# A change to a kernel

A Trainium2 kernel in raw Bass. Each change is traced through the code before it is run; then its result is given, and at the end why.

## The inputs

From the reference program:

~~~python
D_MODEL = 2048
BATCH = 1
SEQ = 256
DEPTH = 2
N_MIXERS = 2
GRID_W = 64
NORM_EPS = 1e-6
MLSTM_HEADS = 4
MLSTM_V_DIM = D_MODEL // MLSTM_HEADS
MLSTM_QK_DIM = MLSTM_V_DIM // 2
MLSTM_CHUNK = 128
MLSTM_F_BIAS_LO = 3.0
MLSTM_F_BIAS_HI = 6.0
MLSTM_IN = 2 * MLSTM_HEADS * MLSTM_QK_DIM + 2 * MLSTM_HEADS * MLSTM_V_DIM + 4 * MLSTM_HEADS
ATTN_HEAD_DIM = 128
ATTN_Q_HEADS = D_MODEL // ATTN_HEAD_DIM
ATTN_KV_HEADS = 4
ATTN_GROUPS = ATTN_Q_HEADS // ATTN_KV_HEADS
ATTN_Q_BLOCK = 128
ROPE_THETA = 10000.0
ATTN_IN = (ATTN_Q_HEADS + 2 * ATTN_KV_HEADS) * ATTN_HEAD_DIM
PEER_HEADS = 8
PEER_N_KEYS = 128
PEER_EXPERTS = PEER_N_KEYS ** 2
PEER_TOPK = 16
PEER_QUERY_DIM = 256
PEER_HALF = PEER_QUERY_DIM // 2
PEER_TOKEN_BLOCK = 128
PEER_V_SCALE = PEER_HEADS ** -0.5
kernel_name = "hybrid_mlstm_axialgqa_peer_encoder"
_drawn_inputs = setup_inputs
def setup_inputs(seed: int = 0) -> dict:
    key = jax.random.key(seed)
    ks = jax.random.split(key, 17)
    n_a = (DEPTH + N_MIXERS - 1) // N_MIXERS
    n_b = DEPTH // N_MIXERS
    f32 = jnp.float32
    nrm = lambda k, shape, scale: jax.random.normal(k, shape, f32) * scale
    gain = lambda k, shape: 1.0 + 0.05 * jax.random.normal(k, shape, f32)
    nq = ATTN_Q_HEADS * ATTN_HEAD_DIM
    f_bias = jnp.linspace(MLSTM_F_BIAS_LO, MLSTM_F_BIAS_HI, MLSTM_HEADS, dtype=f32)
    base = jnp.array([0.0, 1.0, 0.0, 1.0], f32)[:, None] * f_bias[None, :]
    return {
        'x': nrm(ks[0], (BATCH, SEQ, D_MODEL), 1.0),
        'ln_mix': gain(ks[1], (DEPTH, D_MODEL)),
        'ln_ffn': gain(ks[2], (DEPTH, D_MODEL)),
        'mlstm_w_in': nrm(ks[3], (n_a, D_MODEL, MLSTM_IN), D_MODEL ** -0.5),
        'mlstm_gate_bias': base[None] + nrm(ks[4], (n_a, 4, MLSTM_HEADS), 0.1),
        'mlstm_head_norm': gain(ks[5], (n_a, MLSTM_HEADS, MLSTM_V_DIM)),
        'mlstm_w_out': nrm(ks[6], (n_a, MLSTM_HEADS * MLSTM_V_DIM, D_MODEL), (MLSTM_HEADS * MLSTM_V_DIM) ** -0.5),
        'attn_w_in': nrm(ks[7], (n_b, D_MODEL, ATTN_IN), D_MODEL ** -0.5),
        'attn_q_norm': gain(ks[8], (n_b, ATTN_HEAD_DIM)),
        'attn_k_norm': gain(ks[9], (n_b, ATTN_HEAD_DIM)),
        'attn_w_out': nrm(ks[10], (n_b, nq, D_MODEL), nq ** -0.5),
        'peer_wq': nrm(ks[11], (DEPTH, D_MODEL, PEER_HEADS * PEER_QUERY_DIM), D_MODEL ** -0.5),
        'peer_k1': nrm(ks[12], (DEPTH, PEER_N_KEYS, PEER_HALF), PEER_HALF ** -0.5),
        'peer_k2': nrm(ks[13], (DEPTH, PEER_N_KEYS, PEER_HALF), PEER_HALF ** -0.5),
        'peer_u': nrm(ks[14], (DEPTH, PEER_EXPERTS, D_MODEL), D_MODEL ** -0.5),
        'peer_v': nrm(ks[15], (DEPTH, PEER_EXPERTS, D_MODEL), PEER_V_SCALE),
    }
def setup_inputs(seed=0):
    import zlib
    import numpy as np
    out = dict(_drawn_inputs(seed))
    spreads = {}
    factors = {'attn_q_norm': 4.857, 'attn_k_norm': 4.643}
    for name, (base, spread) in spreads.items():
        noise = np.random.default_rng([zlib.crc32(name.encode()), seed]).standard_normal(out[name].shape)
        drawn = base * np.exp(spread * noise) if base else spread * noise
        out[name] = __import__('jax').numpy.asarray(drawn.astype(out[name].dtype))
    for name, factor in factors.items():
        out[name] = (out[name] * factor).astype(out[name].dtype)
    return out
~~~

## The kernel

This version passes the check below. Parts that the changes do not touch are left out, as marked.

~~~python
import concourse.bass as bass
from concourse import mybir
# ... lines 3 to 8 stand in the diff
AX = mybir.AxisListType
P = 128
GRID_W = 64
EPS = 1e-6
# ... lines 13 to 16 left out
C_ID, C_IOTA, C_POW = 0, 128, 144
# ... lines 18 to 23 left out
C_TRI, C_ONES, C_MASK, C_SEL = (C_KEPT + m for m in (M_TRI, M_ONES, M_MASK, M_SEL))
C_ALL = C_KEPT + M_ALL
def constants():
# ... lines 27 to 33 left out
    for d in range(2):
        for b in range(2):
            t = (b * P + r)[:, None]
            seen = (s[None, :] <= t) if d == 0 else (s[None, :] >= t)
            at = C_MASK + (2 * d + b) * 256
# ... lines 39 to 54 left out
        self.eng, self.sem, self.n, self.loop = eng, sem, 0, 0
    def did(self, ins):
        self.n += 1
        ins.then_inc(self.sem, 1)
        return self.loop + self.n
    def need(self, count):
        self.eng.wait_ge(self.sem, count)
def trunk_kernel(nc, consts, x, ln_mix, ln_ffn, m_w_in, m_gate_bias, m_head_norm, m_w_out,
                 a_w_in, a_q_norm, a_k_norm, a_w_out, wq, k1T, k2T, u_tab, v_tab, out):
    D = x.shape[-1]
    KT = D // P
    NB = x.shape[1] // P
    T = NB * P
    M_HEADS, M_V = m_head_norm.shape[1:]
    M_QK = M_V // 2
    NQK, NV = M_HEADS * M_QK, M_HEADS * M_V
    DH = a_q_norm.shape[-1]
    A_HEADS = a_w_out.shape[1] // DH
    A_KV = (a_w_in.shape[2] // DH - A_HEADS) // 2
    HEADS = wq.shape[2] // (2 * P)
    TOPK = 16
    CH = 512
    QK = KT // 4
    SLOT = QK * CH
    NU, NVS = 4, 8
    UNITS = NB * HEADS
    assert SLOT == D and NB == 2 and T == 256 and M_V == CH and DH == P
# ... lines 82 to 94 stand in the diff
        bias = sb("bias", 16)
        small = sb("small", 40)
        keysT = sb("keysT", 2 * P)
        qkgain = sb("qkgain", 2 * P)
        ident = const[:, C_ID:C_ID + P]
        tri = [shared[:, M_TRI + d * P:M_TRI + (d + 1) * P] for d in range(2)]
        ones = shared[:, M_ONES:M_ONES + P]
        iota = const[:, C_IOTA:C_IOTA + 16]
# ... lines 103 to 108 stand in the diff
        u_rows, v_rows = (t.rearrange("l e d -> (l e) d") for t in (u_tab, v_tab))
        banks = [ctx.enter_context(nc.psum_tensor(f"bank{i}", [P, CH], F32)) for i in range(8)]
        acc, trb, mis = banks[0:4], banks[4:6], banks[6:8]
        consts_in, shared_in, gain_in = sem("consts_in"), sem("shared_in"), sem("gain_in")
        x_in = [sem("x_in0"), sem("x_in1")]
        keys_in, wg_in, qkg_in = sem("keys_in"), sem("wg_in"), sem("qkg_in")
        dve_done, act_done = sem("dve_done"), sem("act_done")
# ... lines 116 to 122 stand in the diff
        gates_full, exp_in, exp_out, ls_ready, cum_full = (sem(n) for n in ("gates_full", "exp_in", "exp_out", "ls_ready", "cum_full"))
        a_ready, bc_full, bc_used = sem("a_ready"), sem("bc_full"), sem("bc_used")
        negm_ready, en_ready, decay_ready = sem("negm_ready"), sem("en_ready"), sem("decay_ready")
# ... lines 126 to 132 stand in the diff
        u_landed = [sem(f"u_landed{s}") for s in range(NU)]
        v_landed = [sem(f"v_landed{s}") for s in range(NVS)]
        u_used = sem("u_used")
        v_used = sem("v_used")
        tanh_in, tanh_out, w_ready, diag_ready = sem("tanh_in"), sem("tanh_out"), sem("w_ready"), sem("diag_ready")
        x_out, stored = sem("x_out"), sem("stored")
        mproj = arena[:, :].rearrange("p (b n) -> p b n", b=NB)
        m_v = mproj[:, :, 2 * NQK:2 * NQK + NV]
# ... lines 141 to 147 stand in the diff
        aT = sb("aT", T, rows=8)
        m_M, m_negM, m_nm, m_en, m_den, m_dn, m_rr = (sb(f"m_stat{i}", 16) for i in range(7))
# ... lines 150 to 154 left out
        a_t1 = arena[:, 8192:9216].rearrange("p (b h d) -> p b h d", b=NB, d=DH)
# ... lines 156 to 162 stand in the diff
        scores_bh = scores.rearrange("p (b r) -> p b r", b=NB)
        wq_slot = [arena[:, (4 + i) * D:(5 + i) * D].rearrange("p (k n) -> p k n", n=2 * P) for i in range(2)]
        taken = [0]
        def tile(cols, dt=F32):
# ... lines 167 to 180 left out
        GR = {}
# ... lines 182 to 191 left out
        def wait_groups(eng, first, n):
            for par in range(2):
                last = max((g for g in range(first, first + n) if g % 2 == par), default=None)
                if last is not None:
                    eng.wait_ge(tr_out[par], last // 2 + 1)
        def copy_group(eng, copy, g, dst, cols=512, rows=P):
            eng.wait_ge(tr_full[g % 2], g // 2 + 1)
            src = trb[g % 2][0:rows, 0:cols]
# ... lines 200 to 208 stand in the diff
        LAST_GROUPS = GROUPS[:-1] + [(k, k + 1) for k in range(TOPK - 4, TOPK)]
        EXTRA = len(LAST_GROUPS) - len(GROUPS)
        W_CH = {"m_in": (0, 12), "m_out": (12, 4), "a_in": (16, 6), "a_out": (22, 4)}
        M_CHUNKS = 16
        ALL_CHUNKS = 26
# ... lines 214 to 219 left out
        def _(sp):
            sp.dma_start(xb[0], x[0, 0:P, :]).then_inc(x_in[0], 16)
            sp.dma_start(const[:, :], consts[:, 0:C_KEPT]).then_inc(consts_in, 16)
            sp.dma_start(xb[1], x[0, P:2 * P, :]).then_inc(x_in[1], 16)
# ... lines 224 to 244 stand in the diff
                    if l:
                        sp.wait_ge(sc_out, HEADS + 1)
                    sp.dma_start(keysT[:, i * P:(i + 1) * P], keys[i][l]).then_inc(keys_in, 16)
# ... lines 248 to 258 left out
            sp.wait_ge(h_ready, 8)
            load_queries(0)
# ... lines 261 to 267 stand in the diff
            for b in range(NB):
                sp.wait_ge(x_out, 4 * (NB + b + 1))
                sp.dma_start(out[0, b * P:(b + 1) * P, :], xb[b]).then_inc(stored, 16)
            sp.wait_ge(stored, 16 * NB)
        @block.gpsimd
        def _(pool):
# ... lines 274 to 278 left out
            def norm(s):
                for b in range(NB):
# ... lines 281 to 287 stand in the diff
                    for par in range(2):
                        gu = pair * 2 + (l * UNITS + par)
# ... lines 290 to 293 left out
                        for k in range(TOPK):
# ... lines 295 to 299 left out
                            ).then_inc(u_landed[k % NU], 16)
                            pool.wait_ge(v_used, gu * TOPK + (k + 1))
                            settle(pool)
                            nc.gpsimd.indirect_dma_start(
# ... lines 304 to 319 stand in the diff
        def _(act):
            st = Steps(act, act_done)
            copy = nc.scalar.copy
            act.sem_inc(acc_out, 4)
# ... lines 324 to 334 left out
            def copy_groups(name, b, dst):
# ... lines 336 to 349 stand in the diff
            for b in range(NB):
# ... lines 351 to 374 stand in the diff
            for i in range(8):
                act.wait_ge(h_full, i + 1)
                b, head = i // 4, i % 4
                nc.scalar.copy(m_h[:, b, head * M_V:(head + 1) * M_V], acc[i % 4][:, :]).then_inc(h_out, 1)
# ... lines 379 to 386 stand in the diff
                    lo, hi = blocks.start, blocks.stop
                    act.wait_ge(rq_full, n + 1)
                    nc.scalar.copy(q_nat[:, lo * 2 * P:hi * 2 * P], mis[0][:, lo * 2 * P:hi * 2 * P]).then_inc(rq_out, 1)
# ... lines 390 to 436 left out
                unit(base + UNITS - 1, False, LAST_GROUPS)
                results(1)
# ... lines 439 to 461 stand in the diff
            for g in range(2):
                if (GR["akT"] + g) % 2 == 0:
                    copy_group(act, copy, GR["akT"] + g, a_kT[:, 2 * g:2 * g + 2, :])
# ... lines 465 to 470 stand in the diff
                    if h >= 2:
                        act.wait_ge(tr_full[(GR["apt"] + h - 2) % 2], (GR["apt"] + h - 2) // 2 + 1)
                    for b in range(NB):
                        nc.scalar.activation(a_P[h % 2][:, b, :], mis[h % 2][:, b * T:(b + 1) * T], ACT.Exp,
                                             bias=a_nmx[:, 2 * (h % 2) + b:2 * (h % 2) + b + 1],
                                             accum_out=a_sum[:, 2 * (h % 2) + b:2 * (h % 2) + b + 1]).then_inc(ap_ready, 1)
                if 1 <= h <= A_HEADS and (GR["apt"] + h - 1) % 2 == 0:
                    if h >= 3:
                        act.wait_ge(o_full, h - 2)
# ... lines 480 to 491 stand in the diff
                pe.wait_ge(xn_ready, 2 * s + b + 1)
                transposes(name, xn[b], b)
            def transposes(name, src, b, ready=None):
                for q in range(4):
                    g = GR[name] + 4 * b + q
                    if ready is not None:
                        pe.wait_ge(ready, 4 * b + q + 1)
                    wait_bank(pe, g)
                    for i in range(4):
                        f = 4 * q + i
# ... lines 502 to 538 stand in the diff
                    pe.wait_ge(wq_landed[i], h * 16 + (l * HEADS * 16 + 16))
                for b in blocks:
                    for k in range(KT):
                        last = mm(mis[0][:, b * 2 * P:(b + 1) * 2 * P], actT[:, k, b * P:(b + 1) * P],
                                  wq_slot[k // 8][:, k % 8, :], start=(k == 0), stop=(k == KT - 1),
                                  skip_group_check=True)
# ... lines 545 to 559 left out
            def next_first(l):
                pe.wait_ge(keys_in, 32 * (l + 1))
                norm(2 * l + 1, f"n{2 * l + 1}", 0)
                router(l, 0, (0,))
            for b in range(NB):
                norm(0, "n0", b)
# ... lines 566 to 575 stand in the diff
                for d in range(2):
                    o = mis[1][:, b * 8 + d * 4:b * 8 + d * 4 + 4]
# ... lines 578 to 583 left out
            for g in range(8):
                wait_bank(pe, GR["qk"] + g)
                for i in range(4):
# ... lines 587 to 593 stand in the diff
                last = tp(trb[GR["a"] % 2][0:8, b * P:(b + 1) * P], ga[:, b * 8:(b + 1) * 8], ident)
            last.then_inc(tr_full[GR["a"] % 2], 1)
            wait_groups(pe, GR["a"], 1)
            for i in range(8):
                if i >= 2:
# ... lines 599 to 605 stand in the diff
                if i >= 2:
# ... lines 607 to 609 left out
                for d in range(M_QK // P):
# ... lines 611 to 623 stand in the diff
            for i in range(8):
# ... lines 625 to 631 left out
                last.then_inc(h_full, 1)
# ... lines 633 to 639 stand in the diff
                        mm(acc[n][:, :], ident, xb[b][:, n * CH:(n + 1) * CH], start=True, stop=False,
                           skip_group_check=True)
# ... lines 642 to 662 left out
                unit(base + UNITS - 1, True)
# ... lines 664 to 670 stand in the diff
                for i in range(4):
# ... lines 672 to 692 left out
            for h in range(A_HEADS + 1):
# ... lines 694 to 703 left out
                if h >= 1:
# ... lines 705 to 709 left out
                    for s in range(NB):
                        last = mm(acc[o % 4][:, 0:T], aproj[:, s, (A_HEADS + A_KV + kv) * P:(A_HEADS + A_KV + kv + 1) * P],
# ... lines 712 to 718 stand in the diff
            v = nc.vector
            st = Steps(dve, dve_done)
            did, need = st.did, st.need
            copy = v.tensor_copy
            dve.sem_inc(u_used, NU)
            dve.sem_inc(w_ready, 4)
            def norm(s, b, gain_no):
                dve.wait_ge(ssq_ready, 2 * s + b + 1)
                v.tensor_scalar(ms[:, b:b + 1], ssq[:, b:b + 1], 1.0 / D, EPS, ALU.mult, ALU.add).then_inc(ms_ready, 1)
                dve.wait_ge(rstd_ready, 2 * s + b + 1)
                dve.wait_ge(gain_in, 16 * (gain_no + 1))
                v.scalar_tensor_tensor(out=xn[b], in0=xb[b], scalar=rstd[:, b:b + 1], in1=gain[:, :],
                                       op0=ALU.mult, op1=ALU.mult).then_inc(xn_ready, 1)
            def copy_groups(name, groups, dst):
                for g in groups:
                    if (GR[name] + g) % 2:
                        copy_group(dve, copy, GR[name] + g, dst(g))
# ... lines 736 to 796 left out
            def add_output(first, l):
                stage, gain_no = 2 * l + 1, 2 * l + 2
                for c in range(4):
                    for b in range(NB):
# ... lines 801 to 807 stand in the diff
                            norm(stage, b, gain_no)
                            copy_groups(f"n{stage}", range(4 * b, 4 * b + 4), norm_dst)
                        if c == 3 and b == 0:
                            topk(l, l * UNITS, 0, l * (HEADS + 1) + 1)
# ... lines 812 to 818 stand in the diff
                                    mis[0][:, 0:32].rearrange("p (b g) -> p b g", b=NB),
# ... lines 820 to 822 left out
            g_i, g_f = g4[:, :, 0, :], g4[:, :, 1, :]
# ... lines 824 to 829 stand in the diff
            need(did(v.tensor_tensor(gz[:, 0:16], ge[:, 0:16], gr[:, 0:16], ALU.mult)))
# ... lines 831 to 847 left out
            for i in range(8):
# ... lines 849 to 855 stand in the diff
            need(st.n)
# ... lines 857 to 859 left out
            for i in range(8):
                head, b = i // 2, i % 2
                dve.wait_ge(s_full, i + 1)
# ... lines 863 to 869 stand in the diff
            need(did(v.scalar_tensor_tensor(out=m_dn[:, :], in0=m_den[:, :], scalar=-1.0, in1=m_den[:, :],
                                            op0=ALU.mult, op1=ALU.max)))
# ... lines 872 to 882 stand in the diff
            dve.wait_ge(gain_in, 32)
            dve.wait_ge(acc_out, 4 + 24)
# ... lines 885 to 894 stand in the diff
                for head in range(M_HEADS):
                    at = m_h[:, b, head * M_V:(head + 1) * M_V]
                    i = 4 * b + head
# ... lines 898 to 904 stand in the diff
# ... lines 905 to 946 left out
                with dve.Fori(0, HEADS - 1) as h:
                    at = st.n
# ... lines 949 to 954 left out
                with dve.Fori(0, HEADS - 1) as h:
                    at = st.n
# ... lines 957 to 960 left out
# ... lines 961 to 969 stand in the diff
            for c in range(5):
                par = c % 2
# ... lines 972 to 1004 left out
            def maxima(h):
                c = slice(2 * (h % 2), 2 * (h % 2) + 2)
                dve.wait_ge(as_full, h + 1)
# ... lines 1008 to 1013 stand in the diff
                    maxima(h + 1)
                if h < A_HEADS:
# ... lines 1016 to 1018 left out
                    for b in range(NB):
                        v.tensor_scalar(a_P[h % 2][:, b, :], a_P[h % 2][:, b, :],
                                        a_rs[:, 2 * (h % 2) + b:2 * (h % 2) + b + 1], None, ALU.mult).then_inc(an_ready, 1)
                if h >= 1 and (GR["apt"] + h - 1) % 2:
# ... lines 1023 to 1028 stand in the diff
        "attn_q_norm", "attn_k_norm", "attn_w_out", "peer_wq", "peer_k1", "peer_k2", "peer_u", "peer_v"]
# ... lines 1030 to 1051 left out
~~~

## The check

Each version is built for the chip and then run in the instruction-level simulator with its race detector on. The run must end, and the outputs must be finite and agree with the reference within bounds. A version can fail by a data race, a semaphore race, a deadlock, NaN or inf, wrong values, a read of memory that it has not written, or a refusal by the build. The simulator fills memory that was never written with NaN and refuses most reads of bytes that still belong to an earlier tile. The race detector takes semaphore waits and drains, with what follows from them, as order. Queue order serves between TensorE's matmuls and transposes, except in the row-tile case below; on another engine it does not order a compute instruction's write after an earlier compute instruction's read, whatever the distance. It also counts as data races, when nothing orders them, two engines on one PSUM bank and 32-partition quadrant, reads included; two matmuls from different row tiles of one tiling mode into one bank and quadrant; and two Pool instructions in which different Q7 cores both read or both write the same 16 partitions, the cores being counted from each operand's start partition. A wait on an engine's compute instruction covers its earlier compute instructions. Most reads of SBUF or PSUM bytes last written under another tensor's name are refused, padding included.

## Change 1, to the kernel above

~~~diff
--- before.py
+++ after.py
@@ -3,6 +3,7 @@
 from contextlib import ExitStack
 import numpy as np
 F32 = mybir.dt.float32
+F32R = mybir.dt.float32r
 U32 = mybir.dt.uint32
 ALU = mybir.AluOpType
 ACT = mybir.ActivationFunctionType
@@ -82,13 +83,19 @@
     with ExitStack() as ctx:
         def sb(name, cols, dt=F32, rows=P):
             return ctx.enter_context(nc.sbuf_tensor(name, [rows, cols], dt))
+        placed = {}
+        def sb_placed(name, cols):
+            placed[name] = -(-nc.sbuf_base // 32) * 32
+            return sb(name, cols)
+        def parts_in(name, cols, host, at=0):
+            return nc.alloc_sbuf_tensor_at(name, [P, cols], F32R, offset=placed[host] + 4 * at)
         def sem(name):
             return ctx.enter_context(nc.semaphore(name))
         const = sb("const", C_KEPT)
         shared = sb("shared", 3072)
         x_sb = sb("x_sb", NB * D)
-        actT_sb = sb("actT_sb", KT * T)
-        ring_sb = sb("ring_sb", (NU + NVS) * SLOT)
+        actT_sb = sb_placed("actT_sb", KT * T)
+        ring_sb = sb_placed("ring_sb", (NU + NVS) * SLOT)
         arena = sb("arena", 3 * NB * D)
         gain = sb("gain", D)
         w_gate = sb("w_gate", KT * 16)
@@ -103,6 +110,11 @@
         xb = [x_sb[:, b * D:(b + 1) * D] for b in range(NB)]
         actT = actT_sb[:, :].rearrange("p (k t) -> p k t", t=T)
         ring = [ring_sb[:, s * SLOT:(s + 1) * SLOT] for s in range(NU + NVS)]
+        w_parts = parts_in("w_parts", 8 * SLOT, "ring_sb")
+        w_lo_of = [w_parts[:, j * SLOT:(j + 1) * SLOT] for j in range(4)]
+        w_hi_of = [w_parts[:, (4 + j) * SLOT:(5 + j) * SLOT] for j in range(4)]
+        actT_hi = parts_in("actT_hi", KT * T, "actT_sb")[:, :].rearrange("p (k t) -> p k t", t=T)
+        actT_lo = parts_in("actT_lo", KT * T, "ring_sb", 10 * SLOT)[:, :].rearrange("p (k t) -> p k t", t=T)
         xn = [arena[:, b * D:(b + 1) * D] for b in range(NB)]
         ssq, ms, rstd = small[:, 0:2], small[:, 8:10], small[:, 16:18]
         EXPERTS = u_tab.shape[1]
@@ -116,7 +128,10 @@
         ssq_ready, ms_ready, rstd_ready, xn_ready = sem("ssq_ready"), sem("ms_ready"), sem("rstd_ready"), sem("xn_ready")
         tr_full = [sem("tr_full_act"), sem("tr_full_dve")]
         tr_out = [sem("tr_out_act"), sem("tr_out_dve")]
-        w_landed = [sem(f"w_landed{s}") for s in range(8)]
+        tr_hi = sem("tr_hi")
+        w_landed = [sem(f"w_landed{j}") for j in range(4)]
+        w_hi = sem("w_hi")
+        w_lo = [sem(f"w_lo{j}") for j in range(4)]
         w_used = sem("w_used")
         first_full = sem("first_full")
         acc_out = sem("acc_out")
@@ -126,7 +141,7 @@
         s_full, s_used, p_ready = sem("s_full"), sem("s_used"), sem("p_ready")
         h_full, h_out, msh_ready, rh_ready, h_ready = (sem(n) for n in ("h_full", "h_out", "msh_ready", "rh_ready", "h_ready"))
         sq_ready, msq_ready, rq_ready, qk_ready = (sem(n) for n in ("sq_ready", "msq_ready", "rq_ready", "qk_ready"))
-        as_full, amax_ready, ap_ready, an_ready, o_full, o_out = (sem(n) for n in ("as_full", "amax_ready", "ap_ready", "an_ready", "o_full", "o_out"))
+        as_full, amax_ready, ap_ready, an_ready, o_full, o_hi, o_out = (sem(n) for n in ("as_full", "amax_ready", "ap_ready", "an_ready", "o_full", "o_hi", "o_out"))
         wq_landed = [sem("wq_landed0"), sem("wq_landed1")]
         rq_full, rq_out, rt_full, rt_out, sc_full, sc_out = (sem(n) for n in ("rq_full", "rq_out", "rt_full", "rt_out", "sc_full", "sc_out"))
         top_ready, gexp_ready, idx_ready, idx_taken = (sem(n) for n in ("top_ready", "gexp_ready", "idx_ready", "idx_taken"))
@@ -141,7 +156,8 @@
         m_o = mproj[:, :, 2 * NQK + NV:2 * NQK + 2 * NV]
         m_h = mproj[:, :, 0:NV]
         m_qkT = ring_sb[:, 8 * SLOT:10 * SLOT].rearrange("p (k t) -> p k t", t=T)
-        m_D = ring_sb[:, 10 * SLOT:12 * SLOT].rearrange("p (u t) -> p u t", t=T)
+        def m_D(u):
+            return mproj[:, u // 8, (u % 8) * T:(u % 8 + 1) * T]
         m_PT = actT_sb[:, 0:M_HEADS * 2 * T].rearrange("p (h s t) -> p h s t", h=M_HEADS, s=NB)
         g_sb, gf, ge, gd, gr, gz, gz2, gp = (sb(f"gate{i}", 32) for i in range(8))
         gls, ga, gB = sb("gls", 16), sb("ga", 16), sb("gB", 16)
@@ -156,7 +172,7 @@
         a_t2 = arena[:, 9216:10240].rearrange("p (b h d) -> p b h d", b=NB, d=DH)
         a_kT = ring[8][:, 0:A_KV * T].rearrange("p (k t) -> p k t", t=T)
         a_P = [ring[9][:, i * 512:(i + 1) * 512].rearrange("p (b s) -> p b s", b=NB) for i in range(2)]
-        a_PT = [ring[10][:, i * 512:(i + 1) * 512].rearrange("p (s t) -> p s t", s=NB) for i in range(2)]
+        a_PT = [ring[9][:, 1024 + i * 512:1024 + (i + 1) * 512].rearrange("p (s t) -> p s t", s=NB) for i in range(2)]
         a_mx, a_nmx, a_sum, a_rs = (sb(f"a_stat{i}", 4) for i in range(4))
         q_ssq, q_ms, q_r = sb("q_ssq", 8), sb("q_ms", 8), sb("q_r", 8)
         scores = arena[:, 2 * D:4 * D]
@@ -200,9 +216,29 @@
             if len(dst.shape) == 3:
                 src = src.rearrange("p (k t) -> p k t", t=dst.shape[2])
             copy(dst, src).then_inc(tr_out[g % 2], 1)
-        def norm_dst(g):
+        def norm_dst(g, of=None):
             b, q = g // 4, g % 4
-            return actT[:, 4 * q:4 * q + 4, b * P:(b + 1) * P]
+            return (actT if of is None else of)[:, 4 * q:4 * q + 4, b * P:(b + 1) * P]
+        SPLIT = {name: 8 * i for i, name in enumerate(("n0", "h", "n2"))}
+        def hi_groups(act, copy, name, b):
+            for g in range(4 * b, 4 * b + 4):
+                at = GR[name] + g
+                act.wait_ge(tr_full[at % 2], at // 2 + 1)
+                copy(norm_dst(g, actT_hi), trb[at % 2][:, :].rearrange("p (k t) -> p k t", t=P)).then_inc(tr_hi, 1)
+        def lo_groups(dve, name, b):
+            for g in range(4 * b, 4 * b + 4):
+                at = GR[name] + g
+                dve.wait_ge(tr_hi, SPLIT[name] + g + 1)
+                nc.vector.tensor_tensor(norm_dst(g, actT_lo), trb[at % 2][:, :].rearrange("p (k t) -> p k t", t=P),
+                                        norm_dst(g, actT_hi).bitcast(F32), ALU.subtract).then_inc(tr_out[at % 2], 1)
+        def hi_weights(act, c, quarters):
+            for j in quarters:
+                act.wait_ge(w_landed[j], c * 16 + 16)
+                nc.scalar.copy(w_hi_of[j], ring[j]).then_inc(w_hi, 1)
+        def lo_weights(eng, ops, c, quarters):
+            for j in quarters:
+                eng.wait_ge(w_hi, c * 4 + (j + 1))
+                ops.tensor_tensor(w_lo_of[j], ring[j], w_hi_of[j].bitcast(F32), ALU.subtract).then_inc(w_lo[j], 1)
         def qkT_dst(g):
             return m_qkT[:, 2 * g:2 * g + 2, :]
         GROUPS = [(k, k + 4) for k in range(0, TOPK, 4)]
@@ -224,21 +260,13 @@
             sp.dma_start(w_gate[:, :].rearrange("p (k n) -> p k n", n=16),
                          m_w_in[0, :, 2 * NQK + 2 * NV:].rearrange("(k p) n -> p k n", p=P)).then_inc(wg_in, 16)
             sp.dma_start(bias[:, :], m_gate_bias[0].rearrange("t h -> (t h)").partition_broadcast(P)).then_inc(wg_in, 16)
-            def load_chunks(w, first, n, after=None):
-                def load_pair(pair, after=None):
-                    for par in range(2):
-                        if par and after is not None:
-                            after()
-                        for j in range(4):
-                            c4 = pair * 8 + (4 * (first + par) + j + 1)
-                            sp.wait_ge(w_used, c4)
-                            src = w[j * CH:(j + 1) * CH, bass.ds(pair * (2 * CH) + par * CH, CH)]
-                            sp.dma_start(ring[4 * par + j].rearrange("p (k n) -> p k n", n=CH),
-                                         src.rearrange("(k p) n -> p k n", p=P)).then_inc(w_landed[4 * par + j], 16)
-                if after is not None:
-                    load_pair(0, after)
-                with sp.Fori(0 if after is None else 1, n // 2) as pair:
-                    load_pair(pair)
+            def load_chunks(w, first, n):
+                with sp.Fori(0, n) as c:
+                    for j in range(4):
+                        sp.wait_ge(w_used, c * 4 + (4 * first + j + 1))
+                        src = w[j * CH:(j + 1) * CH, bass.ds(c * CH, CH)]
+                        sp.dma_start(ring[j].rearrange("p (k n) -> p k n", n=CH),
+                                     src.rearrange("(k p) n -> p k n", p=P)).then_inc(w_landed[j], 16)
             def load_queries(l):
                 keys = [k1T, k2T]
                 for i in range(2):
@@ -261,7 +289,7 @@
             for i, g in enumerate((a_q_norm, a_k_norm)):
                 sp.dma_start(qkgain[:, i * P:(i + 1) * P], g[0].partition_broadcast(P)).then_inc(qkg_in, 16)
             sp.wait_ge(u_used, NU + UNITS * TOPK)
-            load_chunks(a_w_in[0], *W_CH["a_in"], after=lambda: sp.wait_ge(v_used, NVS + UNITS * TOPK))
+            load_chunks(a_w_in[0], *W_CH["a_in"])
             load_chunks(a_w_out[0], *W_CH["a_out"])
             sp.wait_ge(o_full, A_HEADS)
             load_queries(1)
@@ -281,7 +309,7 @@
                     pool.wait_ge(ms_ready, 2 * s + b + 1)
                     rsqrt_of(rstd[:, b:b + 1], ms[:, b:b + 1], 1).then_inc(rstd_ready, 1)
             def gathers(l):
-                pool.wait_ge(w_used, 8 + 4 * (M_CHUNKS if l == 0 else ALL_CHUNKS))
+                pool.wait_ge(w_used, 4 + 4 * (M_CHUNKS if l == 0 else ALL_CHUNKS))
                 if l:
                     pool.wait_ge(acc_out, 4 + 2 * ALL_CHUNKS)
                 with pool.Fori(0, UNITS // 2) as pair:
@@ -304,16 +332,26 @@
                                 out=v_slot[k % NVS], out_offset=None, in_=v_rows,
                                 in_offset=bass.IndirectOffsetOnAxis(ap=idx_cur[par][:, k:k + 1], axis=0),
                             ).then_inc(v_landed[k % NVS], 16)
+            def lo_chunks(first, end):
+                with pool.Fori(first, end) as c:
+                    lo_weights(pool, nc.gpsimd, c, range(4))
             norm(0)
+            lo_chunks(1, 13)
             for b in range(NB):
                 pool.wait_ge(msh_ready, b + 1)
                 rsqrt_of(h_r[:, 4 * b:4 * b + 4], h_ms[:, 4 * b:4 * b + 4], 4).then_inc(rh_ready, 1)
+            lo_chunks(13, 16)
             norm(1)
             gathers(0)
             norm(2)
+            lo_weights(pool, nc.gpsimd, 17, range(3))
             for c in range(5):
                 pool.wait_ge(msq_ready, c + 1)
                 rsqrt_of(q_r[:, :], q_ms[:, :], 8).then_inc(rq_ready, 1)
+                lo_weights(pool, nc.gpsimd, 17 + c, [3])
+                lo_weights(pool, nc.gpsimd, 18 + c, range(3))
+            lo_weights(pool, nc.gpsimd, 22, [3])
+            lo_chunks(23, 26)
             norm(3)
             gathers(1)
         @block.scalar
@@ -336,14 +374,19 @@
                 for g in range(4 * b, 4 * b + 4):
                     if (GR[name] + g) % 2 == 0:
                         copy_group(act, copy, GR[name] + g, dst(g))
-            def project(dst, first, pair0, pair1, func=ACT.Copy):
-                with act.Fori(pair0, pair1) as pair:
+            def split_ahead(c, quarters=3):
+                hi_weights(act, c, [3])
+                hi_weights(act, c + 1, range(quarters))
+            def project(dst, c0, c1, func=ACT.Copy):
+                with act.Fori(c0 // 2, c1 // 2) as pair:
                     for par in range(2):
+                        c = pair * 2 + par
+                        split_ahead(c)
                         for b in range(NB):
                             if b == 0:
-                                act.wait_ge(first_full, pair * 2 + (first + par + 1))
+                                act.wait_ge(first_full, c + 1)
                             else:
-                                act.wait_ge(w_used, pair * 8 + (8 + 4 * (first + par) + 4))
+                                act.wait_ge(w_used, c * 4 + 8)
                             nc.scalar.activation(dst[:, b, bass.ds(pair * (2 * CH) + par * CH, CH)],
                                                  acc[2 * par + b][:, :], func).then_inc(acc_out, 1)
             load_gain(0)
@@ -351,24 +394,25 @@
                 square(0, b)
             act.dma_start(shared[:, 0:M_ALL], consts[:, C_KEPT:C_ALL]).then_inc(shared_in, 16)
             for b in range(NB):
-                copy_groups("n0", b, norm_dst)
+                hi_groups(act, copy, "n0", b)
+            hi_weights(act, 0, range(3))
             act.wait_ge(xn_ready, 2)
             load_gain(1)
             act.wait_ge(exp_in, 1)
             nc.scalar.activation(ge[:, 0:16], gf[:, 0:16], ACT.Exp, scale=-1.0).then_inc(exp_out, 1)
-            project(mproj, 0, 0, 2)
+            project(mproj, 0, 4)
             for g in range(8):
                 if (GR["qk"] + g) % 2 == 0:
                     copy_group(act, copy, GR["qk"] + g, qkT_dst(g))
-            project(mproj, 0, 2, 3)
+            project(mproj, 4, 6)
             copy_group(act, copy, GR["a"], aT[:, :], cols=T, rows=8)
-            project(mproj, 0, 3, 4)
+            project(mproj, 6, 8)
             act.wait_ge(negm_ready, 1)
             nc.scalar.activation(m_en[:, :], m_nm[:, :], ACT.Exp).then_inc(en_ready, 1)
             for i in range(16):
-                nc.scalar.activation(m_D[:, i, :], m_D[:, i, :], ACT.Exp,
+                nc.scalar.activation(m_D(i), m_D(i), ACT.Exp,
                                      bias=m_negM[:, i:i + 1]).then_inc(decay_ready, 1)
-            project(mproj, 0, 4, 6, ACT.Sigmoid)
+            project(mproj, 8, 12, ACT.Sigmoid)
             for h in range(M_HEADS):
                 if (GR["pt"] + h) % 2 == 0:
                     copy_group(act, copy, GR["pt"] + h, m_PT[:, h, :, :])
@@ -379,8 +423,14 @@
                 if i:
                     st.need(st.n)
                 st.did(nc.scalar.activation(h_junk, acc[i % 4][:, :], ACT.Square, accum_out=h_ssq[:, i:i + 1]))
-            for b in range(NB):
-                copy_groups("h", b, norm_dst)
+                if i == 3:
+                    hi_weights(act, 12, [3])
+            for b in range(NB):
+                hi_groups(act, copy, "h", b)
+            hi_weights(act, 13, range(3))
+            with act.Fori(13, 15) as c:
+                split_ahead(c)
+            hi_weights(act, 15, [3])
             def peer(l):
                 def router(h, blocks=slice(0, NB)):
                     n = h + (l * (HEADS + 1) + 1) if blocks != slice(0, 1) else l * (HEADS + 1)
@@ -439,23 +489,29 @@
             act.wait_ge(h_ready, 8)
             load_gain(2)
             peer(0)
-            copy_groups("n2", 0, norm_dst)
+            hi_groups(act, copy, "n2", 0)
+            hi_weights(act, 16, [0])
             square(2, 1)
-            copy_groups("n2", 1, norm_dst)
+            hi_weights(act, 16, [1, 2, 3])
+            hi_groups(act, copy, "n2", 1)
             act.wait_ge(xn_ready, 6)
             load_gain(4)
             for c in range(5):
                 par = c % 2
+                if c:
+                    hi_weights(act, 16 + c, [3])
+                hi_weights(act, 17 + c, range(3))
                 if c:
                     act.wait_ge(msq_ready, c)
                 for b in range(NB):
                     if b == 0:
                         act.wait_ge(first_full, W_CH["a_in"][0] + c + 1)
                     else:
-                        act.wait_ge(w_used, 8 + 4 * (W_CH["a_in"][0] + c) + 4)
+                        act.wait_ge(w_used, 4 + 4 * (W_CH["a_in"][0] + c) + 4)
                     nc.scalar.activation(a_sq[:, b * CH:(b + 1) * CH], acc[2 * par + b][:, :],
                                          ACT.Square).then_inc(sq_ready, 1)
-            act.wait_ge(w_used, 8 + 4 * (W_CH["a_in"][0] + 5) + 4)
+            split_ahead(21)
+            act.wait_ge(w_used, 4 + 4 * (W_CH["a_in"][0] + 5) + 4)
             act.wait_ge(acc_out, 4 + 2 * (M_CHUNKS + 5))
             for b in range(NB):
                 nc.scalar.copy(aproj[:, b, 5 * CH:6 * CH], acc[2 + b][:, :]).then_inc(acc_out, 1)
@@ -465,6 +521,7 @@
             for g in range(8):
                 if (GR["aqT"] + g) % 2 == 0:
                     copy_group(act, copy, GR["aqT"] + g, actT[:, 2 * g:2 * g + 2, :])
+            hi_weights(act, 22, [3])
             for h in range(A_HEADS + 2):
                 if h < A_HEADS:
                     act.wait_ge(amax_ready, h + 1)
@@ -480,12 +537,16 @@
                     copy_group(act, copy, GR["apt"] + h - 1, a_PT[(h - 1) % 2])
                 if h >= 2:
                     act.wait_ge(o_full, h - 1)
-                    nc.scalar.copy(actT[:, h - 2, :], acc[(h - 2) % 4][:, 0:T]).then_inc(o_out, 1)
+                    nc.scalar.copy(actT_hi[:, h - 2, :], acc[(h - 2) % 4][:, 0:T]).then_inc(o_hi, 1)
+            hi_weights(act, 23, range(3))
+            with act.Fori(23, 25) as c:
+                split_ahead(c)
+            hi_weights(act, 25, [3])
             peer(1)
         @block.tensor
         def _(pe):
             mm, tp = nc.tensor.matmul, nc.tensor.transpose
-            pe.sem_inc(w_used, 8)
+            pe.sem_inc(w_used, 4)
             pe.sem_inc(v_used, NVS)
             pe.wait_ge(consts_in, 16)
             def norm(s, name, b):
@@ -502,37 +563,46 @@
                         last = tp(trb[g % 2][:, i * P:(i + 1) * P], src[:, f * P:(f + 1) * P], ident)
                     last.then_inc(tr_full[g % 2], 1)
                 wait_groups(pe, GR[name] + 4 * b, 4)
-            def project(first, pair0, pair1, second=None, within=None):
-                def products(pair, second=None, within=None):
-                    for par in range(2):
+            def project(first, end, second=None, within=None):
+                def quarter(c, par, b, j):
+                    if j == 0:
+                        pe.wait_ge(acc_out, c * 2 + (b + 1))
+                    if b == 0:
+                        pe.wait_ge(w_lo[j], c + 1)
+                    for k in range(QK):
+                        x_hi, x_lo = (t[:, QK * j + k, b * P:(b + 1) * P] for t in (actT_hi, actT_lo))
+                        w_hi_k, w_lo_k = (t[j][:, k * CH:(k + 1) * CH] for t in (w_hi_of, w_lo_of))
+                        for i, (xp, wp) in enumerate(((x_hi, w_hi_k), (x_hi, w_lo_k), (x_lo, w_hi_k))):
+                            last = mm(acc[2 * par + b][:, :], xp, wp, start=(j == 0 and k == 0 and i == 0),
+                                      stop=(j == 3 and k == QK - 1 and i == 2), skip_group_check=True)
+                    if b == 1:
+                        last.then_inc(w_used, 1)
+                    elif j == 3:
+                        last.then_inc(first_full, 1)
+                def by_quarters(c, par):
+                    for j in range(4):
                         for b in range(NB):
-                            if par == 0 and b == 1 and second is not None:
-                                second()
-                            pe.wait_ge(acc_out, pair * 4 + (2 * (first + par) + b + 1))
-                            for j in range(4):
-                                if par == 1 and b == 1 and j == 2 and within is not None:
-                                    within()
-                                if b == 0:
-                                    pe.wait_ge(w_landed[4 * par + j], pair * 16 + (16 * (first // 2) + 16))
-                                for k in range(QK):
-                                    last = mm(acc[2 * par + b][:, :], actT[:, QK * j + k, b * P:(b + 1) * P],
-                                              ring[4 * par + j][:, k * CH:(k + 1) * CH],
-                                              start=(j == 0 and k == 0), stop=(j == 3 and k == QK - 1),
-                                              skip_group_check=True)
-                                if b == 1:
-                                    last.then_inc(w_used, 1)
-                            if b == 0:
-                                last.then_inc(first_full, 1)
+                            quarter(c, par, b, j)
+                def by_blocks(c, second=None, within=None):
+                    for b in range(NB):
+                        if b == 1 and second is not None:
+                            second()
+                        for j in range(4):
+                            if b == 1 and j == 2 and within is not None:
+                                within()
+                            quarter(c, c % 2, b, j)
                 if second is not None:
-                    products(pair0, second)
-                    pair0 = pair0 + 1
+                    by_blocks(first, second)
+                    by_quarters(first + 1, 1)
+                    first += 2
+                stop = end - 2 if within is not None else end
+                if first < stop:
+                    with pe.Fori(first // 2, stop // 2) as pair:
+                        for par in range(2):
+                            by_quarters(pair * 2 + par, par)
                 if within is not None:
-                    pair1 = pair1 - 1
-                if pair0 < pair1:
-                    with pe.Fori(pair0, pair1) as pair:
-                        products(pair)
-                if within is not None:
-                    products(pair1, None, within)
+                    by_quarters(end - 2, 0)
+                    by_blocks(end - 1, None, within)
             def router(l, h, blocks=(0, 1)):
                 n = h + (l * (HEADS + 1) + 1) if blocks != (0,) else l * (HEADS + 1)
                 for i in range(2):
@@ -566,10 +636,12 @@
             pe.wait_ge(wg_in, 32)
             for b in range(NB):
                 for k in range(KT):
-                    last = mm(mis[0][:, b * 16:(b + 1) * 16], actT[:, k, b * P:(b + 1) * P],
-                              w_gate[:, k * 16:(k + 1) * 16], start=(k == 0), stop=(k == KT - 1))
+                    for i, part in enumerate((actT_hi, actT_lo)):
+                        last = mm(mis[0][:, b * 16:(b + 1) * 16], part[:, k, b * P:(b + 1) * P].bitcast(F32),
+                                  w_gate[:, k * 16:(k + 1) * 16], start=(k == 0 and i == 0),
+                                  stop=(k == KT - 1 and i == 1))
             last.then_inc(gates_full, 1)
-            project(0, 0, 2)
+            project(0, 4)
             pe.wait_ge(shared_in, 16)
             pe.wait_ge(ls_ready, 1)
             for b in range(NB):
@@ -587,7 +659,7 @@
                     tile, b = 2 * g + i // 2, i % 2
                     last = tp(trb[(GR["qk"] + g) % 2][:, i * P:(i + 1) * P], mproj[:, b, tile * P:(tile + 1) * P], ident)
                 last.then_inc(tr_full[(GR["qk"] + g) % 2], 1)
-            project(0, 2, 3)
+            project(4, 6)
             pe.wait_ge(a_ready, 1)
             wait_bank(pe, GR["a"])
             for b in range(NB):
@@ -599,7 +671,7 @@
                     pe.wait_ge(bc_used, 2 * (i - 1))
                 mm(mis[i % 2][:, 0:T], shared[0:8, M_SEL + i * P:M_SEL + (i + 1) * P], aT[:, :],
                    start=True, stop=True).then_inc(bc_full, 1)
-            project(0, 3, 4)
+            project(6, 8)
             wait_groups(pe, GR["qk"], 8)
             for i in range(8):
                 head, b = i // 2, i % 2
@@ -611,13 +683,13 @@
                     last = mm(mis[i % 2][:, 0:T], m_qkT[:, 2 * head + d, b * P:(b + 1) * P],
                               m_qkT[:, NQK // P + 2 * head + d, :], start=(d == 0), stop=(d == M_QK // P - 1))
                 last.then_inc(s_full, 1)
-            project(0, 4, 6)
+            project(8, 12)
             for h in range(M_HEADS):
                 wait_bank(pe, GR["pt"] + h)
                 pe.wait_ge(p_ready, 2 * h + 2)
                 for i in range(4):
                     s, b = i // 2, i % 2
-                    last = tp(trb[(GR["pt"] + h) % 2][:, i * P:(i + 1) * P], m_D[:, 2 * h + b, s * P:(s + 1) * P], ident)
+                    last = tp(trb[(GR["pt"] + h) % 2][:, i * P:(i + 1) * P], m_D(2 * h + b)[:, s * P:(s + 1) * P], ident)
                 last.then_inc(tr_full[(GR["pt"] + h) % 2], 1)
             pe.wait_ge(acc_out, 4 + 24)
             wait_groups(pe, GR["pt"], M_HEADS)
@@ -633,7 +705,7 @@
             transposes("h", m_h[:, 0], 0, h_ready)
             pe.wait_ge(h_out, 8)
             pe.wait_ge(act_done, 8)
-            project(12, 0, 2, second=lambda: transposes("h", m_h[:, 1], 1, h_ready), within=lambda: next_first(0))
+            project(12, 16, second=lambda: transposes("h", m_h[:, 1], 1, h_ready), within=lambda: next_first(0))
             def peer(l):
                 def seed(b):
                     for n in range(4):
@@ -664,7 +736,7 @@
             peer(0)
             norm(2, "n2", 0)
             pe.wait_ge(x_out, 4 * NB)
-            project(16, 0, 3, second=lambda: norm(2, "n2", 1))
+            project(16, 22, second=lambda: norm(2, "n2", 1))
             pe.wait_ge(qk_ready, 10)
             for g in range(2):
                 wait_bank(pe, GR["akT"] + g)
@@ -712,7 +784,7 @@
                                   a_PT[o % 2][:, s, :], start=(s == 0), stop=(s == NB - 1))
                     last.then_inc(o_full, 1)
             pe.wait_ge(o_out, A_HEADS)
-            project(22, 0, 2, within=lambda: next_first(1))
+            project(22, 26, within=lambda: next_first(1))
             peer(1)
         @block.vector
         def _(dve):
@@ -801,7 +873,7 @@
                         if b == 0:
                             dve.wait_ge(first_full, first + c + 1)
                         else:
-                            dve.wait_ge(w_used, 8 + 4 * (first + c) + 4)
+                            dve.wait_ge(w_used, 4 + 4 * (first + c) + 4)
                         at = xb[b][:, c * CH:(c + 1) * CH]
                         v.tensor_tensor(at, acc[2 * (c % 2) + b][:, :], at, ALU.add).then_inc(acc_out, 1)
                         if c == 3:
@@ -812,7 +884,9 @@
             dve.wait_ge(consts_in, 16)
             for b in range(NB):
                 norm(0, b, 0)
-            copy_groups("n0", range(8), norm_dst)
+            for b in range(NB):
+                lo_groups(dve, "n0", b)
+            lo_weights(dve, v, 0, range(3))
             dve.wait_ge(gates_full, 1)
             dve.wait_ge(wg_in, 32)
             n = did(v.tensor_tensor(g_sb[:, :].rearrange("p (b g) -> p b g", b=NB),
@@ -824,6 +898,7 @@
             def w4(t):
                 return t[:, 0:16].rearrange("p (x h) -> p x h", h=4)
             v.scalar_tensor_tensor(out=w4(gf), in0=g_f, scalar=-1.0, in1=g_f, op0=ALU.mult, op1=ALU.max).then_inc(exp_in, 1)
+            lo_weights(dve, v, 0, [3])
             dve.wait_ge(exp_out, 1)
             need(did(v.tensor_scalar(gd[:, 0:16], ge[:, 0:16], 2.0, None, ALU.add)))
             need(did(v.reciprocal(gr[:, 0:16], gd[:, 0:16])))
@@ -849,7 +924,7 @@
                 dve.wait_ge(bc_full, i + 1)
                 for b in range(NB):
                     mask = shared[:, M_MASK + (2 * (i // 4) + b) * 256:M_MASK + (2 * (i // 4) + b + 1) * 256]
-                    v.tensor_tensor_reduce(m_D[:, 2 * i + b, :], mis[i % 2][:, 0:T], mask, 1.0, 0.0, ALU.add,
+                    v.tensor_tensor_reduce(m_D(2 * i + b), mis[i % 2][:, 0:T], mask, 1.0, 0.0, ALU.add,
                                            ALU.max, m_M[:, 2 * i + b:2 * i + b + 1]).then_inc(bc_used, 1)
             dve.wait_ge(bc_used, 16)
             did(v.tensor_scalar(m_negM[:, :], m_M[:, :], -1.0, None, ALU.mult))
@@ -863,7 +938,7 @@
                 for d in range(2):
                     k = (d * M_HEADS + head) * 2 + b
                     dve.wait_ge(decay_ready, k + 1)
-                    v.tensor_tensor_reduce(m_D[:, k, :], mis[i % 2][:, 0:T], m_D[:, k, :], M_QK ** -0.5, 0.0,
+                    v.tensor_tensor_reduce(m_D(k), mis[i % 2][:, 0:T], m_D(k), M_QK ** -0.5, 0.0,
                                            ALU.mult, ALU.add, m_den[:, k:k + 1]).then_inc(s_used, 1)
             dve.wait_ge(s_used, 16)
             dve.wait_ge(en_ready, 1)
@@ -872,11 +947,11 @@
             need(did(v.tensor_tensor(m_dn[:, :], m_dn[:, :], m_en[:, :], ALU.max)))
             need(did(v.reciprocal(m_rr[:, :], m_dn[:, :])))
             for i in range(8):
-                did(v.tensor_scalar(m_D[:, i, :], m_D[:, i, :], m_rr[:, i:i + 1], None, ALU.mult))
+                did(v.tensor_scalar(m_D(i), m_D(i), m_rr[:, i:i + 1], None, ALU.mult))
             for i in range(8):
                 need(st.n - 7 + i)
-                v.scalar_tensor_tensor(out=m_D[:, i, :], in0=m_D[:, 8 + i, :], scalar=m_rr[:, 8 + i:9 + i],
-                                       in1=m_D[:, i, :], op0=ALU.mult, op1=ALU.add).then_inc(p_ready, 1)
+                v.scalar_tensor_tensor(out=m_D(i), in0=m_D(8 + i), scalar=m_rr[:, 8 + i:9 + i],
+                                       in1=m_D(i), op0=ALU.mult, op1=ALU.add).then_inc(p_ready, 1)
             for h in range(M_HEADS):
                 if (GR["pt"] + h) % 2:
                     copy_group(dve, copy, GR["pt"] + h, m_PT[:, h, :, :])
@@ -885,10 +960,12 @@
             for b in range(NB):
                 did(v.tensor_tensor(m_o[:, b, :], m_o[:, b, :], gain[:, :], ALU.mult))
             gated = st.n
-            for b in range(NB):
+            def head_ms(b):
                 dve.wait_ge(act_done, 4 * b + 4)
                 c = slice(4 * b, 4 * b + 4)
                 v.tensor_scalar(h_ms[:, c], h_ssq[:, c], 1.0 / M_V, EPS, ALU.mult, ALU.add).then_inc(msh_ready, 1)
+            head_ms(0)
+            for b in range(NB):
                 dve.wait_ge(h_out, 4 * b + 4)
                 dve.wait_ge(rh_ready, b + 1)
                 need(gated)
@@ -898,7 +975,9 @@
                     v.scalar_tensor_tensor(out=at, in0=at, scalar=h_r[:, i:i + 1],
                                            in1=m_o[:, b, head * M_V:(head + 1) * M_V],
                                            op0=ALU.mult, op1=ALU.mult).then_inc(h_ready, 1)
-                copy_groups("h", range(4 * b, 4 * b + 4), norm_dst)
+                if b == 0:
+                    head_ms(1)
+                lo_groups(dve, "h", b)
             add_output(12, 0)
             def peer(l):
                 def unit(b, gu, nxt, groups=GROUPS):
@@ -961,9 +1040,12 @@
                 st.n = at + UNIT_STEPS * (HEADS - 1)
                 unit(1, base + UNITS - 1, None, LAST_GROUPS)
             peer(0)
-            for b in range(NB):
-                norm(2, b, 3)
-                copy_groups("n2", range(4 * b, 4 * b + 4), norm_dst)
+            norm(2, 0, 3)
+            lo_groups(dve, "n2", 0)
+            lo_weights(dve, v, 16, [0])
+            norm(2, 1, 3)
+            lo_weights(dve, v, 16, [1, 2, 3])
+            lo_groups(dve, "n2", 1)
             dve.wait_ge(qkg_in, 32)
             need(did(v.tensor_scalar(qkgain[:, 0:P], qkgain[:, 0:P], DH ** -0.5, None, ALU.mult)))
             HC = CH // DH
@@ -1008,6 +1090,10 @@
                 need(did(v.tensor_reduce(a_mx[:, c], mis[h % 2][:, :].rearrange("p (b s) -> p b s", b=NB),
                                          AX.X, ALU.max)))
                 v.tensor_scalar(a_nmx[:, c], a_mx[:, c], -1.0, None, ALU.mult).then_inc(amax_ready, 1)
+            def output_lo(h):
+                dve.wait_ge(o_hi, h + 1)
+                v.tensor_tensor(actT_lo[:, h, :], acc[h % 4][:, 0:T], actT_hi[:, h, :].bitcast(F32),
+                                ALU.subtract).then_inc(o_out, 1)
             maxima(0)
             for h in range(A_HEADS + 1):
                 if h + 1 < A_HEADS:
@@ -1023,6 +1109,9 @@
                     if h >= 3:
                         dve.wait_ge(o_full, h - 2)
                     copy_group(dve, copy, GR["apt"] + h - 1, a_PT[(h - 1) % 2])
+                if h >= 2:
+                    output_lo(h - 2)
+            output_lo(A_HEADS - 1)
             add_output(22, 1)
             peer(1)
 _INS = ["x", "ln_mix", "ln_ffn", "mlstm_w_in", "mlstm_gate_bias", "mlstm_head_norm", "mlstm_w_out", "attn_w_in",
~~~

### Trace

1. The hunks, in order.
- `F32R`, `sb_placed` and `parts_in` add aliases. `w_parts` covers ring slots 0-7 (`w_lo_of` 0-3, `w_hi_of` 4-7). `actT_hi` lies over `actT_sb`, and `actT_lo` over slots 10-11.
- Semaphores `tr_hi`, `w_hi`, `w_lo[4]` and `o_hi` are new, and `w_landed` shrinks to 4.
- `m_D` moves to `mproj[:, u // 8, (u % 8) * T:...]`. `a_PT` moves to the upper half of `ring[9]`.
- Helpers `hi_groups`, `lo_groups`, `hi_weights`, `lo_weights` are added.
- SP loads one chunk into slots 0-3. The `after` wait on `v_used` goes.
- Pool gets `lo_chunks`, ACT gets `split_ahead`, and PE runs three products per k and orders chunks by quarters.
- Gates read hi and lo parts bitcast to F32.
- `w_used` starts at 4. DVE does low parts, `head_ms` and `output_lo`.

2. Bytes and names. One slot is 2048 fp32 columns. `w_parts` is 8*2048, and `actT_lo` is 16*256 = 4096 columns, exactly slots 10-11. `m_qkT` holds 8-9. `ops.tensor_tensor(w_lo_of[j], ring[j], w_hi_of[j].bitcast(F32), ALU.subtract)` works in place: `ring[j]` was last written by the DMA under `ring_sb`, `w_hi_of` under `w_parts`. PE then reads both under `w_parts`. The gates read `actT_hi` and `actT_lo` under their writers' names. Later `n1`, `aqT` and `m_PT` are written under `actT_sb` before they are read so. No stale name appears.

3. Weight hand-over. SP for chunk c, quarter j waits for `w_used` at 4c+j+1. With 4 initial credits, chunk 0 asks for 1..4, chunk 1 asks for 5..8, and chunk 25 asks for 101..104. PE increments after block 1 of each quarter, in j order, so credit 5 comes from chunk 0, quarter 0. ACT waits for `w_landed[j]` at 16c+16, with one load per semaphore in flight, so the full count means landed data, as the Trainium skill's DMA page requires. ACT rewrites `w_hi_of[j]` only after that landing, hence after PE's reads. The subtract follows `w_hi` and PE follows `w_lo[j]` at c+1.

4. Is the single `w_hi` counter met in order? ACT issues 0:{0,1,2}; then `split_ahead(0..11)` gives 0:3, 1:{0,1,2}, ..., 11:3, 12:{0,1,2}. 12:3 is at i == 3. Then come 13:{0,1,2}, two `split_ahead`, and 15:3. After the first expert phase come 16:0, 16:{1,2,3}, 17:{0,1,2}, 17:3, ..., 21:3, 22:{0,1,2}, 22:3, up to 25:3. The count 4c+j+1 holds throughout.

5. Two engines increment `w_lo[j]`. DVE does chunks 0 and 16, Pool the rest. Can Pool's chunk 1 overtake DVE's chunk 0? Chunk 1 lands only after PE's quarter in chunk 0, which waited for DVE's increment. The same chain separates 15, 16 and 17. `tr_out[0]`, now raised by DVE for split groups and ACT for others, is separated by PE's bank waits and `tr_full`; `wait_groups` also drains each split set. No wait can be met by the wrong increment.

6. Start-up deadlock? DVE does 0:{0,1,2}, waits for `gates_full`, raises `exp_in`, then waits for 0:3. ACT waits for `exp_in`, does the exponential, then 0:3. PE needs neither for the gates. ACT next waits for 1:{0,1,2}, which needs chunk 0's first three quarters. `by_quarters` does b=0 and b=1 per quarter, so these finish without quarter 3 or an evacuation. A middle trip c=6 asks for `acc_out` 13 and 14, that is, evacuation of chunk 4. This holds.

7. The output projection. Pool must finish 12:3 before `rh_ready`. ACT makes 12:3 at i=3, from a landing needing `w_used` 52, reached when chunk 11 ends. DVE calls `head_ms(1)` before low group h0, needing `act_done` 8, which needs no h transpose. `by_blocks(12, second)` runs block 0, transposes h block 1, then block 1. ACT asks for chunk 13 only after both h halves. Chunk 13, chunk 14 and `by_blocks(15, None, within)` follow. Pool reaches `norm(1)` after 15:3, whose landing needs only chunk 14. Nothing circles.

8. Attention projection. Chunk 16 block 0 needs all four DVE low parts; `norm(2, 1)` between them depends on ACT's square and Pool's rsqrt, not PE's chunk 16. For c=0, ACT does 17:{0,1,2} and the squares, then at c=1 does 17:3. Pool already did low 17:{0,1,2}, answers `msq_ready` 1, then does 17:3 and 18:{0,1,2}. PE chunk 18 needs `acc_out` 37, from DVE after `rq_ready` 1. The last trip c=4 does 20:3, 21:{0,1,2}; the following `split_ahead(21)` and Pool's c=4 match. ACT's `acc_out` wait is 4+42 = 46, five chunks beyond 36. This closes.

9. `m_D` over q and k. Units 0-7 take `mproj` block 0 columns 0:2048, units 8-15 block 1. DVE first writes after `bc_full`; PE issued the qk transposes and `project(4, 6)` earlier, whose chunk 5 wait for `acc_out` 12 covers all evacuations of chunks 0-3. v and o start at 2048. `m_h` overlays the same bytes. ACT writes it after `h_full`; PE by then completed the pt transposes, and DVE's reads precede `p_ready`. Ordered.

10. The removed `v_used` wait. ACT writes slots 4-7 from chunk 16 after `hi_groups` for n2, which waits for PE transposes issued after the expert matmuls. DVE writes slots 10-11 after `tr_hi`, through the same chain. In the other direction, gathers wait for 4+64 = 68 and 4+104 = 108, the ends of chunks 15 and 25. Closed.

11. PSUM splitting. ACT reads a transpose bank, raises `tr_hi`, then DVE reads it and raises `tr_out`; ACT moves to the other bank. For head outputs, `o_hi` orders ACT before DVE and `o_out` releases the bank. At h=16 DVE asks for `o_hi` 15, made in ACT's iteration 16; `output_lo(15)` follows iteration 17. `actT_hi[:, h, :]` replaces query head h after its scores were read. `a_P` and `a_PT` take disjoint halves of slot 9.

12. Operands. Both sides of the projections are F32R, written as F32R by ACT, DVE or Pool; Pool touches only SBUF, from partition 0. Starts and stops occur once per bank, at the first and last product. `x_hi*w_hi + x_hi*w_lo + x_lo*w_hi` omits only the lo-lo term, a small numerical loss if writes round. The Trainium skill does not state F32R rounding. Lines defining `a_sq`, `h_junk` and the square's output are left out, so overlap with slots 10-11 cannot be examined.

13. Weighing. No fault was found. The riskiest new access is ACT's write to `w_hi_of` after the expert phase; `act.wait_ge(tr_full[at % 2], at // 2 + 1)` in `hi_groups` closes it. What remains is the rounding, the unseen scratch placements and the alias offset. The forecast is a pass.

Verdict before the run: it passes the check (chance of passing: 80 in 100).

### Result

The version passed the check.

## Why change 1 passed

A near version read memory that it had not written, or went out of bounds:

~~~text
RuntimeError: Attempt to read data for sbuf tensor actT_sb (id: 9) accessed memory that's potentially conflicting with
  - actT_hi_50 (line 91, 
~~~

From that version to this one:

~~~diff
--- before.py
+++ after.py
@@ -116,5 +116,4 @@
         actT_hi = parts_in("actT_hi", KT * T, "actT_sb")[:, :].rearrange("p (k t) -> p k t", t=T)
         actT_lo = parts_in("actT_lo", KT * T, "ring_sb", 10 * SLOT)[:, :].rearrange("p (k t) -> p k t", t=T)
-        lo_f32 = ring_sb[:, 10 * SLOT:12 * SLOT].rearrange("p (k t) -> p k t", t=T)
         xn = [arena[:, b * D:(b + 1) * D] for b in range(NB)]
         ssq, ms, rstd = small[:, 0:2], small[:, 8:10], small[:, 16:18]
@@ -232,5 +231,5 @@
                 dve.wait_ge(tr_hi, SPLIT[name] + g + 1)
                 nc.vector.tensor_tensor(norm_dst(g, actT_lo), trb[at % 2][:, :].rearrange("p (k t) -> p k t", t=P),
-                                        norm_dst(g), ALU.subtract).then_inc(tr_out[at % 2], 1)
+                                        norm_dst(g, actT_hi).bitcast(F32), ALU.subtract).then_inc(tr_out[at % 2], 1)
         def hi_weights(act, c, quarters):
             for j in quarters:
@@ -638,8 +637,8 @@
             for b in range(NB):
                 for k in range(KT):
-                    for part in (actT, lo_f32):
-                        last = mm(mis[0][:, b * 16:(b + 1) * 16], part[:, k, b * P:(b + 1) * P],
-                                  w_gate[:, k * 16:(k + 1) * 16], start=(k == 0 and part is actT),
-                                  stop=(k == KT - 1 and part is lo_f32))
+                    for i, part in enumerate((actT_hi, actT_lo)):
+                        last = mm(mis[0][:, b * 16:(b + 1) * 16], part[:, k, b * P:(b + 1) * P].bitcast(F32),
+                                  w_gate[:, k * 16:(k + 1) * 16], start=(k == 0 and i == 0),
+                                  stop=(k == KT - 1 and i == 1))
             last.then_inc(gates_full, 1)
             project(0, 4)
@@ -1094,5 +1093,6 @@
             def output_lo(h):
                 dve.wait_ge(o_hi, h + 1)
-                v.tensor_tensor(actT_lo[:, h, :], acc[h % 4][:, 0:T], actT[:, h, :], ALU.subtract).then_inc(o_out, 1)
+                v.tensor_tensor(actT_lo[:, h, :], acc[h % 4][:, 0:T], actT_hi[:, h, :].bitcast(F32),
+                                ALU.subtract).then_inc(o_out, 1)
             maxima(0)
             for h in range(A_HEADS + 1):
~~~

The rule comes from the check and the message: most reads under one tensor's name of bytes last written under another's are refused. `actT_hi` lies over `actT_sb` and `actT_lo` over ring slots 10-11, so each reader must use the writer's handle. ACT writes the high parts through `norm_dst(g, actT_hi)` and `actT_hi[:, h - 2, :]`.

This version reads them as `norm_dst(g, actT_hi).bitcast(F32)` in `lo_groups`, `actT_hi[:, h, :].bitcast(F32)` in `output_lo`, and `part[:, k, b * P:(b + 1) * P].bitcast(F32)` in the gate matmuls. The bitcast changes the operand's dtype but keeps the name.

The near version read `norm_dst(g)`, `actT[:, h, :]` and, for the gates, `(actT, lo_f32)`. Its message names a read of `actT_sb` conflicting with `actT_hi_50`. The reading instruction is not named; the subtraction in `lo_groups` for n0 is likely, as it comes first. Gate reads through `lo_f32` would meet the same rule against `actT_lo` (not run).

Reads of `ring[j]` are safe because the DMA rewrote it under `ring_sb`, and the in-place low part is then read through `w_lo_of`. Later `actT` reads follow fresh writes through `actT`. The order itself, `tr_hi` before the subtraction and `o_hi` before `output_lo`, is the same in both versions.

On a chip. No chip run of this version is shown, and a pass in the simulator leaves that open.

The trace in hindsight. The forecast was right. Step 2 decided it, with the gates reading "under their writers' names", but it never quoted the two DVE subtractions, whose operands differ in the near version. Step 13 ranked the write to `w_hi_of` as riskiest, not the aliased reads. The recounts hold: `w_used` 52, 68 and 108, `acc_out` 12, 37 and 46, `o_hi` 15. The pass settles step 12's doubts on rounding and scratch placement, and the alias offset, for the simulator only. Step 8's evacuation after `rq_ready` and step 12's scratch rest on left-out lines.

To carry over. When a change lays a second tensor name over a buffer to give it another dtype, list every reader of the bytes written under the new name, subtractions and side matmuls included, and check that each reads through that handle, with a bitcast where it needs the old dtype, and not through the old name.
